# A change to a kernel

A Trainium2 kernel in raw Bass. Each change is traced through the code before it is run; then its result is given, and at the end why.

## The inputs

From the reference program:

~~~python
D_MODEL = 1024
BATCH = 1
SEQ = 256
DEPTH = 1
DEC_BATCH = 8
DEC_SEQ = 1
PAST_LEN = 2048
PAGE_SIZE = 128
POOL_WIDTH = 1024
POOL_WINDOWS = (2, 4, 8, 16)
POOL_GROUPS = len(POOL_WINDOWS)
POOL_GROUP_WIDTH = POOL_WIDTH // POOL_GROUPS
POOL_BUF = max(POOL_WINDOWS) - 1
RET_HEADS = 4
RET_QK_DIM = D_MODEL // RET_HEADS
RET_V_DIM = 2 * D_MODEL // RET_HEADS
RET_QK_WIDTH = RET_HEADS * RET_QK_DIM
RET_V_WIDTH = RET_HEADS * RET_V_DIM
RET_CHUNK = 128
ROPE_BASE = 10000.0
IN_SIZES = (POOL_WIDTH, RET_QK_WIDTH, RET_QK_WIDTH, RET_V_WIDTH, RET_V_WIDTH, D_MODEL, D_MODEL)
IN_WIDTH = sum(IN_SIZES)
IN_SPLITS = tuple(int(s) for s in np.cumsum(IN_SIZES)[:-1])
N_EXPERTS = 32
TOP_K = 4
D_EXPERT = D_MODEL
SWIGLU_LIMIT = 7.0
SWIGLU_ALPHA = 1.702
N_MOD = 6
EPS = 1e-6
kernel_name = "pool_retention_moe_adaln_decode_step"
_drawn_inputs = setup_inputs
def setup_inputs(seed: int = 0) -> dict:
    key = jax.random.key(seed)
    ks = jax.random.split(key, 24)
    f32 = jnp.float32
    D, E, F = D_MODEL, N_EXPERTS, D_EXPERT
    def nrm(k, shape, scale):
        return jax.random.normal(k, shape, f32) * scale
    return {
        "x_prompt": nrm(ks[0], (BATCH, SEQ, D), 1.0),
        "x_sample": nrm(ks[1], (DEC_BATCH, DEC_SEQ, D), 1.0),
        "c_prompt": nrm(ks[2], (BATCH, D), 1.0),
        "c_sample": nrm(ks[3], (DEC_BATCH, D), 1.0),
        "state_pool": nrm(ks[4], (DEPTH, DEC_BATCH, POOL_BUF, POOL_WIDTH), 1.0),
        "state_ret": nrm(ks[5], (DEPTH, DEC_BATCH, RET_HEADS, RET_QK_DIM, RET_V_DIM), 1.0),
        "w_ada": nrm(ks[6], (DEPTH, D, N_MOD * D), 0.5 * D ** -0.5),
        "b_ada": nrm(ks[7], (DEPTH, N_MOD * D), 0.02),
        "norm1_g": 1.0 + nrm(ks[8], (DEPTH, D), 0.1),
        "w_in": nrm(ks[9], (DEPTH, D, IN_WIDTH), D ** -0.5),
        "w_pool": nrm(ks[10], (DEPTH, POOL_GROUPS, POOL_GROUP_WIDTH, POOL_GROUP_WIDTH), POOL_GROUP_WIDTH ** -0.5),
        "pool_scale": 1.0 + nrm(ks[11], (DEPTH, POOL_WIDTH), 0.1),
        "w_up_pool": nrm(ks[12], (DEPTH, POOL_WIDTH, D), POOL_WIDTH ** -0.5),
        "w_up_ret": nrm(ks[13], (DEPTH, RET_V_WIDTH, D), RET_V_WIDTH ** -0.5),
        "w_out": nrm(ks[14], (DEPTH, D, D), D ** -0.5),
        "norm2_g": 1.0 + nrm(ks[15], (DEPTH, D), 0.1),
        "w_router": nrm(ks[16], (DEPTH, D, E), D ** -0.5),
        "b_router": nrm(ks[17], (DEPTH, E), 0.01),
        "w_expert_in": nrm(ks[18], (DEPTH, E, D, 2 * F), D ** -0.5),
        "b_expert_in": nrm(ks[19], (DEPTH, E, 2 * F), 0.01),
        "w_expert_out": nrm(ks[20], (DEPTH, E, F, D), F ** -0.5),
        "b_expert_out": nrm(ks[21], (DEPTH, E, D), 0.01),
        "final_norm_g": 1.0 + nrm(ks[22], (D,), 0.1),
    }
def setup_inputs(seed=0):
    import zlib
    import numpy as np
    out = dict(_drawn_inputs(seed))
    spreads = {}
    factors = {'pool_scale': 2.763, 'b_router': 7.716, 'b_expert_in': 29.991, 'b_expert_out': 36.611}
    for name, (base, spread) in spreads.items():
        noise = np.random.default_rng([zlib.crc32(name.encode()), seed]).standard_normal(out[name].shape)
        drawn = base * np.exp(spread * noise) if base else spread * noise
        out[name] = __import__('jax').numpy.asarray(drawn.astype(out[name].dtype))
    for name, factor in factors.items():
        out[name] = (out[name] * factor).astype(out[name].dtype)
    return out
~~~

## The kernel

This version passes the check below. Parts that the changes do not touch are left out, as marked.

~~~python
from contextlib import ExitStack
import numpy as np
import concourse.bass as bass
from concourse import mybir
F32 = mybir.dt.float32
F32R = mybir.dt.float32r
BF16 = mybir.dt.bfloat16
U32 = mybir.dt.uint32
I32 = mybir.dt.int32
ALU = mybir.AluOpType
ACT = mybir.ActivationFunctionType
AX = mybir.AxisListType.X
P = 128
D = 1024
KC = D // P
TP, TS = 256, 8
T = TP + TS
NB = 1 + TS
COL = 512
HEADS, QK, VD = 4, 256, 512
# ... lines 21 to 24 left out
BUF = 15
E = 32
TOPK = 4
# ... lines 28 to 46 left out
SLOTS = 32
SIDES = P // SLOTS
QUARTER = D // SIDES
OVERS = 8
ITEMS = E + T * TOPK // SLOTS
# ... lines 52 to 57 stand in the diff
CONST = {}
_at = 0
for _name, _w in [("ident", P), ("iota", P), ("selc", T), ("iota3", 3 * E), ("slotval", 3), ("over", 8), ("eye96", 36),
# ... lines 61 to 86 left out
    put("iota", np.tile(np.arange(P), (P, 1)))
# ... lines 88 to 96 left out
    return t
def trunk_kernel(nc, x_prompt, x_sample, c_prompt, c_sample, state_pool, state_ret, w_ada, b_ada, norm1_g, w_in,
# ... lines 99 to 104 stand in the diff
        top = [(nc.sbuf_base + 63) // 64 * 64]
        def at(name, shape, offset, dt=F32):
            return nc.alloc_sbuf_tensor_at(name, shape, dt, offset=offset)
        def size(shape, dt=F32):
            return (int(np.prod(shape[1:])) * (2 if dt == BF16 else 4) + 31) // 32 * 32
        def new(name, shape, dt=F32):
            t = at(name, shape, top[0], dt)
            top[0] += size(shape, dt)
            return t
# ... lines 114 to 126 left out
        ring_at = top[0]
# ... lines 128 to 132 left out
        v_at = top[0]
# ... lines 134 to 169 left out
        top[0] = work
# ... lines 171 to 176 left out
        top[0] = work + (G0 + 16) * T * 4
# ... lines 178 to 181 left out
        onehot = at("onehot", [P, 3, TOPK, E], top[0])
        act = new("act", [2 * SLOTS, COL])
        product = at("product", [P, 3, TOPK, E], top[0])
# ... lines 185 to 190 stand in the diff
        sh_sample = new("sh_sample", [TS, D])
        lin = at("lin", [2 * SLOTS, COL], h_at)
        assert top[0] <= v_at
        rows_at = top[0] = v_at
        rows = new("rows", [P, 3, D])
        assert top[0] <= v_at + 12544
        top[0] = v_at + 12544
# ... lines 198 to 200 left out
        cum_i = new("cum_i", [P, E], I32)
        item_due = new("item_due", [E, ITEMS + 1])
        item_e = new("item_e", [P, ITEMS + 1])
        item_live = new("item_live", [P, ITEMS + 1])
        item_base = new("item_base", [P, ITEMS + 1])
# ... lines 206 to 224 stand in the diff
        sw = new("sw", [NB, E])
        up_a = at("up_a", [P, T], top[0])
        up_b = at("up_b", [P, T], top[0] + size([P, T]))
        picked = new("picked", [P, 3, P])
# ... lines 229 to 234 stand in the diff
        idxf = new("idxf", [P, 3, 8])
        wk = new("wk", [P, 3, TOPK])
# ... lines 237 to 240 left out
        bias_out = new("bias_out", [96, SLOTS], BF16)
# ... lines 242 to 244 left out
        sh_q = new("sh_q", [P, QUARTER])
        assert top[0] <= nc.sbuf_usable_end, (top[0], nc.sbuf_usable_end)
        b_full = at("b_full", [96, 2 * D], v_at + 16384)
# ... lines 248 to 254 stand in the diff
            a, w = CONST[name]
            return ct[0:rows, a:a + w]
        ident = const("ident")
# ... lines 258 to 266 left out
        def sem(name):
            return ctx.enter_context(nc.semaphore(name))
# ... lines 269 to 302 left out
        dve_step = sem("dve_step")
        route_in, bias_in, mask_sum = sem("route_in"), sem("bias_in"), sem("mask_sum")
# ... lines 305 to 311 stand in the diff
        bias_split = sem("bias_split")
        counted, items_summed, dues_ready, dues_summed, xg_taken = sem("counted"), sem("items_summed"), sem("dues_ready"), sem("dues_summed"), sem("xg_taken")
        moe_loaded = [sem(f"moe_loaded{s}") for s in range(CHUNKS)]
        chunk_used = [sem(f"chunk_used{s}") for s in range(CHUNKS)]
        picked_ready, slots_ready, slots_taken = sem("picked_ready"), sem("slots_ready"), sem("slots_taken")
# ... lines 317 to 328 stand in the diff
            order += [("in", n - ADA_FIRST), ("ada", n)]
        shared = len(order)
# ... lines 331 to 336 left out
        def spot(i):
            half = slice(4 * (i % 2), 4 * (i % 2) + 4)
# ... lines 339 to 349 left out
        def _(sp):
            def columns(w, c):
                return w.rearrange("(k p) n -> p k n", p=P)[:, :, c * COL:(c + 1) * COL]
            def fetch(i):
                s = slot_of(i)
                users = [m for m in range(i) if slot_of(m) == s]
                if users:
                    before, m = order[users[-1]]
# ... lines 358 to 361 left out
                kind, n = order[i]
# ... lines 363 to 448 left out
        def _(pe):
# ... lines 450 to 544 left out
            def retained(h, half):
# ... lines 546 to 551 left out
                for c in (2 * half, 2 * half + 1):
# ... lines 553 to 555 left out
                    cols = slice(h * VD + c * P, h * VD + (c + 1) * P)
# ... lines 557 to 682 left out
                    mm = nc.tensor.matmul(ps[0:n, 7, t * E:(t + 1) * E], const("selc", NB)[:, t0:t0 + n], sw[:], start=True, stop=True)
# ... lines 684 to 699 left out
            for j in range(2):
                b0, b1 = ((ring[0], vslot), (ring[2], ring[1]))[j]
                for m in range(4):
# ... lines 703 to 719 left out
                        shifts_routed()
# ... lines 721 to 727 stand in the diff
                pe.wait_ge(xs_sample, k + 1)
# ... lines 729 to 775 left out
            def items_due():
                pe.wait_ge(dues_ready, 1)
# ... lines 778 to 800 stand in the diff
                    if first and t < 2:
# ... lines 802 to 807 left out
                mm.then_inc(xg_ready, 1)
            def pick(q, e):
# ... lines 810 to 813 left out
                mm.then_inc(slots_ready, 1)
# ... lines 815 to 819 left out
            def side(bank, g):
                return ps[SLOTS * g:SLOTS * (g + 1), bank, :]
            def biases(q):
                pe.wait_ge(bias_sel_ready, q + 1)
                pe.wait_ge(hidden_taken, 2 * q + 2)
                for g in range(SIDES):
                    nc.tensor.matmul(side(0, g), bias_sel[:], bsplit[:, g * COL:(g + 1) * COL], start=True, stop=False)
            def hidden(j, e):
                pe.wait_ge(moe_loaded[j], e * 16 + 16)
                w = moe_ring[j][:].rearrange("p k n -> p (k n)").rearrange("p (a n) -> p a n", a=2)
                for a in range(2):
                    for g in range(SIDES):
                        mm = nc.tensor.matmul(side(0, g), xgT[:, a, j * SLOTS:(j + 1) * SLOTS], w[:, a, g * COL:(g + 1) * COL],
                                              start=False, stop=(j == 3 and a == 1))
                mm.then_inc(chunk_used[j], 1)
            def turn_hidden(q):
                pe.wait_ge(act_ready, q + 1)
                pe.sem_inc(paced, 1)
                for a in range(4):
# ... lines 839 to 846 stand in the diff
                    nc.tensor.matmul(side(2, g)[:, 0:QUARTER], bias_out[:], bsplit_out[:, g * QUARTER:(g + 1) * QUARTER], start=True, stop=False)
                pe.wait_ge(act_taken, q + 1)
                for h in range(2):
                    pe.wait_ge(moe_loaded[4 + h], e * 16 + 16)
                    w = moe_ring[4 + h][:].rearrange("p k n -> p (k n)").rearrange("p (a n) -> p a n", a=4)
                    for a in range(4):
                        for g in range(SIDES):
                            mm = nc.tensor.matmul(side(2, g)[:, 0:QUARTER], actT[:, a, h * SLOTS:(h + 1) * SLOTS], w[:, a, g * QUARTER:(g + 1) * QUARTER],
                                                  start=False, stop=(h == 1 and a == 3))
                    mm.then_inc(chunk_used[4 + h], 1)
# ... lines 857 to 860 left out
            pe.wait_ge(xgT_ready, 1)
            hidden(0, 0)
            items_due()
            hidden(1, 0)
# ... lines 865 to 879 stand in the diff
                biases(q)
                pe.wait_ge(xgT_ready, q + 1)
                hidden(0, e)
                turn_hidden(q - 1)
                hidden(1, e)
                outward(q - 1, before)
                gather(q + 1)
# ... lines 887 to 907 stand in the diff
        @block.scalar
        def _(act_e):
# ... lines 910 to 929 left out
            def modulate(h, scale, shift0, count):
                act_e.wait_ge(normed, count)
                for k in range(KC):
                    nc.scalar.activation(h[:, k, 0:TP], h[:, k, 0:TP], ACT.Identity, bias=modT[:, shift0 + k, 0:1],
                                         scale=scale[:, k, 0:1]).then_inc(h_ready, 1)
            act_e.wait_ge(x_copied, KC)
            squares(0)
            for g in range(2):
                act_e.wait_ge(pool_turned, g + 1)
                for k in range(4):
                    mv = nc.scalar.copy(extS[:, 4 * g + k, :, 0:BUF], ps[:, 2 + g, k * 120:(k + 1) * 120].rearrange("p (b t) -> p b t", t=BUF))
                mv.then_inc(pool_copied, 1)
            modulate(hT, scale1, 0, 1)
            def take_keys():
                act_e.wait_ge(late_const, 16)
                for g in range(4):
                    t, hp = g // 2, g % 2
                    act_e.wait_ge(k_turned, g + 1)
                    for h in (2 * hp, 2 * hp + 1):
                        nc.scalar.activation(kdec[:, t, h * QK:(h + 1) * QK], ps[:, V_TURNED[g], (h % 2) * QK:(h % 2 + 1) * QK], ACT.Copy,
                                             scale=const("kdecay")[:, t * HEADS + h:t * HEADS + h + 1]).then_inc(k_copied, 1)
# ... lines 951 to 961 left out
            def make_outer(n):
# ... lines 963 to 966 left out
                for c in range(2):
                    nc.scalar.activation(outer[:, n % 2, c, :], ps[:, 4 + n % 2, :], ACT.Copy,
                                         scale=projT[:, K0 + 2 * h + c, TP + b:TP + b + 1]).then_inc(outer_ready, 1)
# ... lines 970 to 1022 left out
            for k in range(KC):
# ... lines 1024 to 1026 left out
                nc.scalar.activation(xs[:, k, 0:TP], xT[:, k, 0:TP], ACT.Copy, scale=scale2[:, k, 0:1]).then_inc(xs_ready, 1)
# ... lines 1028 to 1031 left out
            for t in range(2):
                for h in range(2):
                    nc.scalar.activation(rows[:, t, h * COL:(h + 1) * COL], ps[:, 2 * t + h, :], ACT.Copy, scale=rstd3[:, t:t + 1]).then_inc(rows_ready, 1)
            act_e.wait_ge(exp_in, 1)
            nc.scalar.activation(wk[:], wk[:], ACT.Exp).then_inc(exp_out, 1)
            act_e.sem_inc(eo_taken, 1)
# ... lines 1038 to 1049 stand in the diff
                act_e.wait_ge(act_turned, q + 1)
# ... lines 1051 to 1071 stand in the diff
                nc.scalar.activation(small[:, 5 + t:6 + t], small[:, 5 + t:6 + t], ACT.Sqrt).then_inc(std_ready, 1)
            act_e.wait_ge(std_ready, 3)
# ... lines 1074 to 1081 left out
        def _(dve):
            done = [0]
            def step(ins):
                done[0] += 1
                ins.then_inc(dve_step, 1)
                dve.wait_ge(dve_step, done[0])
            tt, ts, stt, cp = nc.vector.tensor_tensor, nc.vector.tensor_scalar, nc.vector.scalar_tensor_tensor, nc.vector.tensor_copy
            step(nc.vector.memset(cT[:], 0.0))
            dve.wait_ge(c_turned, 1)
            cp(cT[:, :, 0:NB], ps[:, 7, 0:KC * NB].rearrange("p (k n) -> p k n", n=NB)).then_inc(c_copied, 1)
            dve.wait_ge(vec_turned, 1)
            cp(vecT[:], ps[:, 6, 0:72]).then_inc(vec_copied, 1)
            def norm(h, base):
                dve.wait_ge(sq_summed, base + KC)
                ts(rstd[:], ps[:, 6, 0:T], 1.0 / D, EPS, ALU.mult, ALU.add).then_inc(var_ready, 1)
# ... lines 1097 to 1099 left out
            def modulate_samples(h, scale, shift0):
                step(tt(h[:, :, TP:T], h[:, :, TP:T], scale[:, :, 1:NB], ALU.mult))
                tt(h[:, :, TP:T], h[:, :, TP:T], modT[:, shift0:shift0 + KC, 1:NB], ALU.add).then_inc(samples_ready, 1)
# ... lines 1103 to 1204 left out
            def split_low(i):
                rest, cols = vtok[0:TS, 2, i * D:(i + 1) * D], slice(i * D, (i + 1) * D)
# ... lines 1207 to 1241 left out
            cp(projT[:, V0:V0 + 16, TP:T], ps[:, 6, 0:16 * TS].rearrange("p (c t) -> p c t", t=TS)).then_inc(so_copied, 1)
            for h in range(HEADS):
                dve.wait_ge(o_squared, h + 1)
                step(tt(o_sq[h % 2][:, 0:2, :], o_sq[h % 2][:, 0:2, :], o_sq[h % 2][:, 2:4, :], ALU.add))
                tt(o_sq[h % 2][:, 0, :], o_sq[h % 2][:, 0, :], o_sq[h % 2][:, 1, :], ALU.add).then_inc(o_added, 1)
            dve.wait_ge(o_summed, HEADS)
            ts(o_rs[:], ps[:, 4:8, 0:T], 1.0 / VD, EPS, ALU.mult, ALU.add).then_inc(var_ready, 1)
            def take_pool_branch(first, end):
                for n in range(first, end):
                    dve.wait_ge(up_ready, n + 1)
                    dve.wait_ge(gate_taken, 4 * (IN_BLOCKS - PLAIN))
                    tt(projT[:, U0 + n, :], ps[:, n % 4, 0:T], projT[:, GA0 + n, :], ALU.mult).then_inc(up_taken, 1)
# ... lines 1254 to 1267 left out
            dve.sem_inc(o_normed, 1)
            take_pool_branch(4, KC)
            dve.wait_ge(up_taken, KC)
            for n in range(KC):
# ... lines 1272 to 1274 left out
                dve.sem_inc(up_taken, 1)
                if n == 1:
                    dve.wait_ge(shift_routed, 1)
                    tt(sw[:], ps[0:NB, 4, 0:E], rbias[0:NB], ALU.add).then_inc(sw_ready, 1)
# ... lines 1279 to 1285 stand in the diff
                    dve.wait_ge(spread_rows, 1)
                    step(cp(rb[:, 0:2, :], ps[:, 7, 0:2 * E].rearrange("p (t e) -> p t e", t=2)))
                    step(cp(rb[0:TS, 2, :], ps[0:TS, 7, 2 * E:3 * E]))
                    dve.sem_inc(rb_taken, 1)
            dve.wait_ge(bias_split, 1)
            for n in range(KC):
# ... lines 1292 to 1296 left out
                tt(xT[:, n, TP:T], xT[:, n, TP:T], up_a[:, 0:TS], ALU.add).then_inc(x1_ready, 1)
                dve.wait_ge(x1_ready, n + 1)
                tt(xs[:, n, TP:T], xT[:, n, TP:T], scale2[:, n, 1:NB], ALU.mult).then_inc(xs_sample, 1)
            dve.wait_ge(xs_used, KC)
            cp(lt[:, 0:T], ps[0:2 * E, 6, 0:T]).then_inc(lt_ready, 1)
            dve.wait_ge(lt_turned, 1)
            turned = ps[:, 5, 0:6 * E].rearrange("p (t e) -> p t e", t=3)
            ts(rstd3[:], turned[:, :, E], 1.0 / D, EPS, ALU.mult, ALU.add).then_inc(var_ready, 1)
            dve.wait_ge(std_ready, 3)
            step(nc.vector.reciprocal(rstd3[:], rstd3[:]))
            dve.sem_inc(rstd3_ready, 1)
# ... lines 1308 to 1312 left out
            dve.sem_inc(exp_in, 1)
# ... lines 1314 to 1321 left out
            dve.sem_inc(mask_sum, 1)
# ... lines 1323 to 1325 left out
            dve.sem_inc(hidden_taken, 2)
            for t in range(3):
                ts(picked[:, t, :], const("slot"), rankm[:, t, 0:1], None, ALU.is_equal).then_inc(picked_ready, 1)
            for h in range(2):
                cols = slice(h * COL, (h + 1) * COL)
                stt(rows[0:TS, 2, cols], ps[0:TS, (7, 4)[h], :], rstd3[0:TS, 2:3], sh_sample[:, cols], ALU.mult, ALU.add).then_inc(last_rows_ready, 1)
# ... lines 1332 to 1335 left out
            dve.sem_inc(items_summed, 1)
            dve.wait_ge(xg_ready, 1)
            tt(xg[:], ps[:, 1, 0:QUARTER], sh_q[:], ALU.add).then_inc(xg_taken, 1)
# ... lines 1339 to 1352 stand in the diff
            step(tt(wk[:], wk[:], each(wsum[:], TOPK), ALU.mult))
            step(tt(product[:], onehot[:], wk[:].unsqueeze(3).broadcast_to(shape), ALU.mult))
            step(nc.vector.tensor_reduce(slot_v[:, :, :, 1], product[:].rearrange("p t k e -> p t e k"), AX, ALU.add))
# ... lines 1356 to 1359 left out
            step(tt(item_e[:], ps[:, 1, DUES:DUES + ITEMS + 1], item_live[:], ALU.mult))
            step(cp(item_i[:], item_e[:]))
# ... lines 1362 to 1400 stand in the diff
                ts(glu_l[:], lin[:], LIMIT, -LIMIT, ALU.min, ALU.max).then_inc(glu_step, 1)
                dve.wait_ge(glu_ready, q + 1)
                dve.sem_inc(hidden_taken, 1)
                dve.wait_ge(glu_step, 2 * q + 1)
                stt(glu_l[:], glu_l[:], 1.0, glu_g[:], ALU.add, ALU.mult).then_inc(glu_step, 1)
# ... lines 1406 to 1416 stand in the diff
            def finish_rows(t):
                n = TILES[t][1]
# ... lines 1419 to 1428 stand in the diff
            finish_rows(1)
# ... lines 1430 to 1432 left out
        def _(pool):
            done = [0]
            def step(ins):
                done[0] += 1
                ins.then_inc(pool_step, 1)
                pool.wait_ge(pool_step, done[0])
            tt, ts, cp = nc.gpsimd.tensor_tensor, nc.gpsimd.tensor_scalar, nc.gpsimd.tensor_copy
            pool.wait_ge(h_ready, KC)
            pool.dma_start(ct[:, EARLY_W:CONST_W], consts[:, EARLY_W:CONST_W]).then_inc(late_const, 16)
            for g in range(8):
                pool.dma_start(b_rows[g // 4][GROUP * (g % 4):GROUP * (g % 4 + 1)],
                               b_ada[:, 2 * D + g * COL:2 * D + (g + 1) * COL].broadcast_to([GROUP, COL])).then_inc(rows_biased, 16)
# ... lines 1445 to 1460 left out
            pool.sem_inc(pool_done, 1)
# ... lines 1462 to 1466 left out
            for g in range(4):
                kind, half = g // 2, g % 2
                pool.dma_start(kept_rows[kind, :, half * COL:(half + 1) * COL], mod_stage[1 + kind][GROUP * (2 + half):GROUP * (2 + half) + NB]).then_inc(rows_kept, 16)
# ... lines 1470 to 1472 left out
            cp(sel_split[:], const("sel", 96)).then_inc(split_prepared, 1)
# ... lines 1474 to 1482 left out
            pool.dma_start(sh_first[:], kept_rows[0, 0:1].broadcast_to([TS, D])).then_inc(rows_back, 16)
            for g in range(SIDES):
# ... lines 1485 to 1490 stand in the diff
            for i in range(3):
                pool.dma_start(b_full_out[32 * i:32 * i + 32], b_expert_out[0]).then_inc(bias_in, 16)
            pool.dma_start(routew[:], w_router[0].rearrange("(k p) e -> p k e", p=P)).then_inc(route_in, 16)
            pool.dma_start(rbias[:], b_router.broadcast_to([P, E])).then_inc(route_in, 16)
            pool.wait_ge(bias_in, 96)
            for full, dst in ((b_full[:, 0:D], bsplit[:, 0:D]), (b_full[:, D:2 * D], bsplit[:, D:2 * D]), (b_full_out[:], bsplit_out[:])):
# ... lines 1497 to 1500 left out
                step(cp(high, b_part[:]))
                step(cp(dst[32:64], high[32:64]))
# ... lines 1503 to 1534 stand in the diff
_OUTS = [(1, TP, D), (TS, 1, D), (1, 1, BUF, D), (1, 1, HEADS, QK, VD), (1, TS, BUF, D), (1, TS, HEADS, QK, VD)]
# ... lines 1536 to 1551 left out
~~~

## The check

Each version is built for the chip and then run in the instruction-level simulator with its race detector on. The run must end, and the outputs must be finite and agree with the reference within bounds. A version can fail by a data race, a semaphore race, a deadlock, NaN or inf, wrong values, a read of memory that it has not written, or a refusal by the build. The simulator fills memory that was never written with NaN and refuses most reads of bytes that still belong to an earlier tile.

## Change 1, to the kernel above

~~~diff
--- before.py
+++ after.py
@@ -52,6 +52,8 @@
 SLOT_STEPS = 2
 DUES, BASES = 264, 384
 ACC = 4
+FED_SLOTS, FED_ROWS, FED_OUT, FED_SAMPLES, FED_LAST, FED_ALL = 1, 3, 4, 5, 7, 8
+SUM_NEXT, SUM_LAST, SUM_SAMPLES, SUM_ALL = 2, 3, 4, 5
 CHUNKS = 6
 GAMMA = [float(np.exp(np.log(np.float32(1) - np.float32(2) ** np.float32(-5 - h)))) for h in range(HEADS)]
 TILES = [(0, P), (P, P), (TP, TS)]
@@ -99,6 +101,7 @@
                  w_pool, pool_scale, w_up_pool, w_up_ret, w_out, norm2_g, w_router, b_router, w_expert_in,
                  b_expert_in, w_expert_out, b_expert_out, final_norm_g, consts,
                  y_prompt, y_sample, new_pool_prompt, new_ret_prompt, new_pool_sample, new_ret_sample):
+    moe_rows = nc.dram_tensor("moe_rows", (T, D), F32, kind="Internal").ap()
     kept_rows = nc.dram_tensor("kept_rows", (2, NB, D), F32, kind="Internal").ap()
     ctx = ExitStack()
     with ctx:
@@ -185,6 +188,7 @@
         glu_g = new("glu_g", [2 * SLOTS, COL])
         glu_l = new("glu_l", [2 * SLOTS, COL])
         glu_s = new("glu_s", [2 * SLOTS, COL])
+        ostage = new("ostage", [SLOTS, D])
         assert top[0] <= h_at
         top[0] = h_at
         sh_first = new("sh_first", [TS, D])
@@ -206,19 +210,19 @@
         item_i = new("item_i", [P, ITEMS + 1], I32)
         assert top[0] <= v_at + 14848
         top[0] = v_at + 14848
+        gate_side = new("gate_side", [P, QUARTER])
+        last_i = new("last_i", [P, 1], I32)
+        gate_sample = new("gate_sample", [SIDES * TS, QUARTER])
         out_rows = new("out_rows", [P, QUARTER])
         gated = new("gated", [P, QUARTER])
         slot_rows = new("slot_rows", [P, TP])
         slot_samples = new("slot_samples", [P, SIDES * TS])
         sample_sum = new("sample_sum", [SIDES * TS, QUARTER])
-        slots_f = new("slots_f", [P, ITEMS + 2])
+        slot_f = new("slot_f", [P, 1])
         zero_h = new("zero_h", [SLOTS, COL], BF16)
-        slots_w = new("slots_w", [P, ITEMS + 1])
         assert top[0] <= v_at + 27136
         top[0] = v_at + 27136
-        gate_side = new("gate_side", [P, QUARTER])
-        gate_sample = new("gate_sample", [SIDES * TS, QUARTER])
-        top[0] = v_at + 27136 + size([NB, D])
+        gate_rows = new("gate_rows", [NB, D])
         g_final = new("g_final", [P, D])
         lt = new("lt", [2 * E, 3 * P])
         rb = new("rb", [P, 3, E])
@@ -229,6 +233,9 @@
         bias_sel = new("bias_sel", [96, SLOTS], BF16)
         slot_v = new("slot_v", [P, 3, E, 2])
         rankm = new("rankm", [P, 3, E])
+        slot_u = new("slot_u", [P, 1], U32)
+        slots_u = new("slots_u", [P, ITEMS + 1], U32)
+        slots_w = new("slots_w", [P, ITEMS + 1])
         logits = new("logits", [P, 3, E])
         top8 = new("top8", [P, 3, 8])
         idx8 = new("idx8", [P, 3, 8], U32)
@@ -248,7 +255,8 @@
         b_full_out = at("b_full_out", [96, D], work + (G0 + 16) * T * 4)
         b_part = at("b_part", [96, D], work + G0 * T * 4)
         b_half = at("b_half", [96, D], work + G0 * T * 4 + size([96, D]), BF16)
-        y_out = [at(f"y_out{t}", [P, D], rows_at + 4096 * t) for t in range(3)]
+        y_out = [at(f"y_out{t}", [P, D], ring_at + 4096 * t) for t in range(3)]
+        y_in = [at(f"y_in{t}", [P, D], rows_at + 4096 * t) for t in range(2)]
         y_sq = [at(f"y_sq{t}", [P, D], ring_at + 12288 + 4096 * t) for t in range(3)]
         ps = ctx.enter_context(nc.psum_tensor("ps", [P, 8, 512], F32))
         def const(name, rows=P):
@@ -305,7 +313,7 @@
         routes_ready, exp_in, exp_out, ranked = sem("routes_ready"), sem("exp_in"), sem("exp_out"), sem("ranked")
         rows_biased, rows_kept, rows_back, shift_routed, sw_ready = sem("rows_biased"), sem("rows_kept"), sem("rows_back"), sem("shift_routed"), sem("sw_ready")
         spread_rows, rb_taken, late_in = sem("spread_rows"), sem("rb_taken"), sem("late_in")
-        out_bias_ready = sem("out_bias_ready")
+        moe_cleared, out_bias_ready = sem("moe_cleared"), sem("out_bias_ready")
         xs_ready, xs_sample, xs_used = sem("xs_ready"), sem("xs_sample"), sem("xs_used")
         lt_ready, lt_turned, rstd3_ready = sem("lt_ready"), sem("lt_turned"), sem("rstd3_ready")
         rows_ready = sem("rows_ready")
@@ -317,12 +325,12 @@
         bias_sel_ready, xg_ready, xg_turned, xgT_ready = sem("bias_sel_ready"), sem("xg_ready"), sem("xg_turned"), sem("xgT_ready")
         hidden_taken, glu_ready, sig_ready, glu_step, act_ready = sem("hidden_taken"), sem("glu_ready"), sem("sig_ready"), sem("glu_step"), sem("act_ready")
         act_turned, act_taken = sem("act_turned"), sem("act_taken")
-        eo_taken, out_gated, slots_spread = sem("eo_taken"), sem("out_gated"), sem("slots_spread")
-        gates_in, samples_summed, samples_added = sem("gates_in"), sem("samples_summed"), sem("samples_added")
+        eo_taken, eo_stored, rows_free, slot_u_ready = sem("eo_taken"), sem("eo_stored"), sem("rows_free"), sem("slot_u_ready")
         paced = sem("paced")
         lin_ready = sem("lin_ready")
         last_rows_ready = sem("last_rows_ready")
-        combined, sample_gated = sem("combined"), sem("sample_gated")
+        rows_in, gates_in, gates_spread = sem("rows_in"), sem("gates_in"), sem("gates_spread")
+        sum_fed, combined = sem("sum_fed"), sem("combined")
         y_squared, y_ready, y_stored = sem("y_squared"), sem("y_ready"), sem("y_stored")
         order = [("ada", n) for n in range(ADA_FIRST)]
         for n in range(ADA_FIRST, ADA_CHUNKS):
@@ -721,7 +729,7 @@
                     elif n == 2:
                         shifts_spread()
             pe.wait_ge(up_taken, 2 * KC)
-            pe.wait_ge(rows_back, 16 * 6)
+            pe.wait_ge(rows_back, 16 * 7)
             pe.wait_ge(rb_taken, 1)
             def scaled_turned(k):
                 pe.wait_ge(xs_ready, k + 1)
@@ -778,23 +786,22 @@
                 nc.tensor.matmul(ps[:, 1, DUES:DUES + ITEMS + 1], ones[0:E], item_due[:], start=True, stop=True)
                 nc.tensor.matmul(ps[:, 1, BASES:BASES + ITEMS + 1], item_nb[:], item_due[:], start=True, stop=True).then_inc(dues_summed, 1)
             def sums_begun():
+                pe.wait_ge(sum_fed, FED_ROWS)
                 for g in range(SIDES):
                     nc.tensor.matmul(ps[:, ACC + g, :], zero_h[:, 0:P], zero_h[:], start=True, stop=False)
                     for t in range(2):
+                        half = slice(t * QUARTER, (t + 1) * QUARTER)
                         for k in range(2):
                             nc.tensor.matmul(ps[:, ACC + g, t * QUARTER + k * P:t * QUARTER + (k + 1) * P], xT[:, 2 * g + k, t * P:(t + 1) * P], ident, start=False, stop=False)
-                nc.tensor.matmul(ps[0:SIDES * TS, 2, QUARTER:2 * QUARTER], slot_samples[:], out_rows[:], start=True, stop=True).then_inc(samples_summed, 1)
-            def combine(q, last=False):
-                pe.wait_ge(slots_spread, q + 2)
-                pe.wait_ge(out_gated, q + 2)
-                pe.sem_inc(paced, 1)
+                        nc.tensor.matmul(ps[:, ACC + g, half], ident, y_in[t][:, g * QUARTER:(g + 1) * QUARTER], start=False, stop=False)
+            def combine(last):
+                pe.wait_ge(sum_fed, FED_LAST if last else FED_OUT)
                 for t in range(2):
                     for g in range(SIDES):
                         slots = slice(SLOTS * g, SLOTS * (g + 1))
                         mm = nc.tensor.matmul(ps[:, ACC + g, t * QUARTER:(t + 1) * QUARTER], slot_rows[slots, t * P:(t + 1) * P], gated[slots], start=False, stop=last and t == 1)
-                if last:
-                    mm.then_inc(combined, 1)
-                nc.tensor.matmul(ps[0:SIDES * TS, 2, QUARTER:2 * QUARTER], slot_samples[:], out_rows[:], start=True, stop=True).then_inc(samples_summed, 1)
+                mm.then_inc(combined, 1)
+                nc.tensor.matmul(ps[0:SIDES * TS, 2, QUARTER:2 * QUARTER], slot_samples[:], out_rows[:], start=True, stop=True).then_inc(combined, 1)
             def gather(q, first=False):
                 pe.wait_ge(picked_ready, 3 * q + 3)
                 for t, (t0, n) in enumerate(TILES):
@@ -839,8 +846,6 @@
                     mm = turn(ps[:, 3, 2 * P + 2 * SLOTS * a:2 * P + 2 * SLOTS * (a + 1)], act[:].rearrange("s (p a) -> s a p", a=4)[:, a, :])
                 mm.then_inc(act_turned, 1)
             def outward(q, e):
-                pe.wait_ge(samples_added, q + 2)
-                pe.sem_inc(paced, 1)
                 pe.wait_ge(out_bias_ready, q + 1)
                 pe.wait_ge(eo_taken, q + 1)
                 for g in range(SIDES):
@@ -865,15 +870,14 @@
             pe.wait_ge(routes_ready, 1)
             pick(0, None)
             hidden(2, 0)
-            items = pe.value_load(cum_i[0:1, E - 1:E], min_val=E, max_val=ITEMS)
+            final = pe.value_load(last_i[0:1, 0:1], min_val=E - 1, max_val=ITEMS - 1)
             second = pe.value_load(item_i[0:1, 1:2], min_val=0, max_val=E - 1)
             pe.wait_ge(slots_taken, SLOT_STEPS)
             pick(1, second)
             gather(1)
             hidden(3, 0)
             turn_gathered(1)
-            sums_begun()
-            with pe.Fori(1, items) as q:
+            with pe.Fori(1, final) as q:
                 before = pe.value_load(item_i[0:1, bass.ds(q - 1, 1)], min_val=0, max_val=E - 1)
                 e = pe.value_load(item_i[0:1, bass.ds(q, 1)], min_val=0, max_val=E - 1)
                 after = pe.value_load(item_i[0:1, bass.ds(q + 1, 1)], min_val=0, max_val=E - 1)
@@ -887,21 +891,34 @@
                 hidden(2, e)
                 hidden(3, e)
                 turn_gathered(q + 1)
-                combine(q - 1)
                 pe.wait_ge(slots_taken, SLOT_STEPS * q + SLOT_STEPS)
                 pick(q + 1, after)
-            last = pe.value_load(item_i[0:1, bass.ds(items - 1, 1)], min_val=0, max_val=E - 1)
-            pe.wait_ge(slots_taken, SLOT_STEPS * items + SLOT_STEPS)
-            pe.wait_ge(hidden_taken, 2 * items + 2)
+            last = pe.value_load(item_i[0:1, bass.ds(final, 1)], min_val=0, max_val=E - 1)
+            before = pe.value_load(item_i[0:1, bass.ds(final - 1, 1)], min_val=0, max_val=E - 1)
+            for h in range(2):
+                mm = nc.tensor.matmul(ps[:, ACC + h, :], const("selc", NB)[:, 0:P], gate_rows[:, h * COL:(h + 1) * COL], start=True, stop=True)
+            mm.then_inc(gates_spread, 1)
+            biases(final)
+            pe.wait_ge(xgT_ready, final + 1)
+            hidden(0, last)
+            turn_hidden(final - 1)
+            hidden(1, last)
+            outward(final - 1, before)
+            hidden(2, last)
+            hidden(3, last)
+            sums_begun()
+            combine(False)
+            turn_hidden(final)
+            pe.wait_ge(hidden_taken, 2 * final + 4)
             pe.sem_inc(paced, 1)
             for h in range(2):
                 nc.tensor.matmul(ps[0:TS, h, :], zero_h[:, 0:TS], zero_h[:], start=True, stop=False)
             for k in range(KC):
                 nc.tensor.matmul(ps[0:TS, k // 4, (k % 4) * P:(k % 4 + 1) * P], xT[:, k, TP:T], ident, start=False, stop=False)
-            turn_hidden(items - 1)
-            outward(items - 1, last)
-            combine(items - 1, True)
-            pe.wait_ge(sample_gated, 1)
+            pe.wait_ge(sum_fed, FED_SAMPLES)
+            outward(final, last)
+            combine(True)
+            pe.wait_ge(sum_fed, FED_ALL)
             for g in range(SIDES):
                 mm = nc.tensor.matmul(ps[0:TS, g // 2, (g % 2) * QUARTER:(g % 2 + 1) * QUARTER], ident[0:SIDES * TS, TS * g:TS * (g + 1)], sample_sum[:], start=False, stop=(g % 2 == 1))
             mm.then_inc(combined, 1)
@@ -1038,12 +1055,13 @@
             def take_gathered(q):
                 act_e.wait_ge(xg_turned, q + 1)
                 nc.scalar.copy(xgT[:].rearrange("p a s -> p (a s)"), ps[:, 3, 0:2 * P]).then_inc(xgT_ready, 1)
-            def squash(q):
+            def squash(q, last=False):
                 act_e.wait_ge(chunk_used[3], q + 1)
                 nc.scalar.copy(lin[:], ps[2 * SLOTS:P, 0, :]).then_inc(lin_ready, 1)
                 act_e.wait_ge(lin_ready, q + 1)
                 act_e.sem_inc(hidden_taken, 1)
-                take_gathered(q + 1)
+                if not last:
+                    take_gathered(q + 1)
                 act_e.wait_ge(glu_ready, q + 1)
                 nc.scalar.activation(glu_s[:], glu_g[:], ACT.Sigmoid, scale=ALPHA).then_inc(sig_ready, 1)
             def take_hidden(q):
@@ -1051,21 +1069,33 @@
                 nc.scalar.copy(actT[:].rearrange("p a s -> p (a s)"), ps[:, 3, 2 * P:2 * P + 8 * SLOTS]).then_inc(act_taken, 1)
             def take_outward(q):
                 act_e.wait_ge(chunk_used[5], q + 1)
+                act_e.wait_ge(rows_free, q + 1)
+                act_e.wait_ge(slots_taken, SLOT_STEPS * q + SLOT_STEPS)
+                for g in range(SIDES):
+                    side = slice(SLOTS * g, SLOTS * (g + 1))
+                    mv = nc.scalar.activation(ostage[:, g * QUARTER:(g + 1) * QUARTER], ps[side, 2, 0:QUARTER], ACT.Copy, scale=slots_w[side, bass.ds(q, 1)])
+                mv.then_inc(eo_taken, 1)
+            take_gathered(0)
+            def take_scaled(q):
+                act_e.wait_ge(chunk_used[5], q + 1)
                 act_e.wait_ge(slots_taken, SLOT_STEPS * q + SLOT_STEPS)
                 nc.scalar.activation(out_rows[:], ps[:, 2, 0:QUARTER], ACT.Copy, scale=slots_w[:, bass.ds(q, 1)]).then_inc(eo_taken, 1)
-            take_gathered(0)
+            act_e.wait_ge(moe_cleared, 32)
             act_e.wait_ge(routes_ready, 1)
-            items = act_e.value_load(cum_i[0:1, E - 1:E], min_val=E, max_val=ITEMS)
+            final = act_e.value_load(last_i[0:1, 0:1], min_val=E - 1, max_val=ITEMS - 1)
             squash(0)
-            with act_e.Fori(1, items) as q:
+            with act_e.Fori(1, final) as q:
                 take_hidden(q - 1)
                 take_outward(q - 1)
                 squash(q)
-            take_hidden(items - 1)
-            take_outward(items - 1)
+            take_hidden(final - 1)
+            take_scaled(final - 1)
+            squash(final, True)
+            take_hidden(final)
+            take_scaled(final)
             def square_rows(t):
                 n = TILES[t][1]
-                act_e.wait_ge(combined, (1, 1, 2)[t])
+                act_e.wait_ge(combined, SUM_LAST if t < 2 else SUM_ALL)
                 nc.scalar.activation(cut_rows(y_sq[t][0:n], t), summed(t), ACT.Square, accum_out=small[0:n, 2 + t:3 + t]).then_inc(y_squared, 1)
             def take_root(t):
                 act_e.wait_ge(var_ready, 4 + t)
@@ -1279,7 +1309,7 @@
                 elif n == 2:
                     step(cp(upper_h[:], const("upper")))
                     step(cp(ones_h[:], ones))
-                    dve.wait_ge(rows_back, 16 * 6)
+                    dve.wait_ge(rows_back, 16 * 7)
                     step(tt(sh_sample[:], sh_sample[:], sh_first[:], ALU.subtract))
                     step(nc.vector.memset(rb[:], 0.0))
                     step(nc.vector.memset(lt[:], 0.0))
@@ -1339,14 +1369,8 @@
             dve.wait_ge(counted, 2)
             step(ts(item_due[:], const("iota", E)[:, 0:ITEMS + 1], ps[0:E, 6, 1 + E:2 + E], None, ALU.is_ge))
             step(cp(cum_i[:], ps[:, 6, 1:1 + E]))
+            step(ts(last_i[:], ps[:, 6, E:1 + E], -1.0, None, ALU.add))
             dve.sem_inc(dues_ready, 1)
-            step(nc.vector.memset(slot_samples[:], 0.0))
-            step(nc.vector.memset(slots_f[:, 0:1], -1.0))
-            step(nc.vector.memset(out_rows[:], 0.0))
-            step(nc.vector.memset(sample_sum[:], 0.0))
-            step(nc.vector.memset(zero_h[:], 0.0))
-            dve.sem_inc(samples_added, 1)
-            dve.wait_ge(gates_in, 16 * 2 * SIDES)
             dve.wait_ge(exp_out, 1)
             step(nc.vector.tensor_reduce(wsum[:], wk[:], AX, ALU.add))
             step(nc.vector.reciprocal(wsum[:], wsum[:]))
@@ -1362,39 +1386,18 @@
             step(tt(item_base[:], order, ps[:, 1, BASES:BASES + ITEMS + 1], ALU.subtract))
             step(stt(item_base[:], item_base[:], float(SLOTS), item_live[:], ALU.mult, ALU.mult))
             dve.sem_inc(routes_ready, 1)
-            items = dve.value_load(cum_i[0:1, E - 1:E], min_val=E, max_val=ITEMS)
+            final = dve.value_load(last_i[0:1, 0:1], min_val=E - 1, max_val=ITEMS - 1)
             def choose(q, e):
                 for t in range(3):
                     ts(picked[:, t, :], const("slot"), item_base[:, bass.ds(q, 1)], rankm[:, t, bass.ds(e, 1)], ALU.add, ALU.is_equal).then_inc(picked_ready, 1)
-            def take_slots(q, at_q, at_f):
+            def take_slots(q, at_q):
                 dve.wait_ge(slots_ready, q + 1)
-                ts(slots_f[:, at_f], ps[:, 1, QUARTER:QUARTER + 1], const("skip"), None, ALU.add).then_inc(slots_taken, 1)
+                ts(slots_u[:, at_q], ps[:, 1, QUARTER:QUARTER + 1], const("skip"), None, ALU.add).then_inc(slots_taken, 1)
                 cp(slots_w[:, at_q], ps[:, 1, QUARTER + 1:QUARTER + 2]).then_inc(slots_taken, 1)
-            def spread_slots(q):
-                dve.wait_ge(slots_taken, SLOT_STEPS * q + SLOT_STEPS)
-                for g in range(SIDES):
-                    side = slice(SLOTS * g, SLOTS * (g + 1))
-                    ts(slot_samples[side, TS * g:TS * (g + 1)], const("iota")[side, 0:TS], float(TP), slots_f[side, bass.ds(q, 1)], ALU.add, ALU.is_equal)
-                ts(slot_rows[:, 0:P], const("iota"), slots_f[:, bass.ds(q, 1)], None, ALU.is_equal)
-                ts(slot_rows[:, P:TP], const("iota"), float(P), slots_f[:, bass.ds(q, 1)], ALU.add, ALU.is_equal).then_inc(slots_spread, 1)
-            def add_samples(q):
-                dve.wait_ge(samples_summed, q + 1)
-                dve.wait_ge(samples_added, q + 1)
-                tt(sample_sum[:], sample_sum[:], ps[0:SIDES * TS, 2, QUARTER:2 * QUARTER], ALU.add).then_inc(samples_added, 1)
-            def gate_outward(q):
-                dve.wait_ge(eo_taken, q + 1)
-                tt(gated[:], out_rows[:], gate_side[:], ALU.mult).then_inc(out_gated, 1)
             def take_gathered(q):
                 dve.wait_ge(xg_ready, q + 1)
                 tt(xg[:], ps[:, 1, 0:QUARTER], sh_q[:], ALU.add).then_inc(xg_taken, 1)
-            take_slots(0, slice(0, 1), slice(1, 2))
-            with dve.Fori(0, items) as q:
-                after = dve.value_load(item_i[0:1, bass.ds(q + 1, 1)], min_val=0, max_val=E - 1)
-                dve.wait_ge(slots_ready, q + 1)
-                choose(q + 1, after)
-                spread_slots(q)
-                take_gathered(q + 1)
-                gate_outward(q)
+            def make_act(q):
                 dve.wait_ge(chunk_used[3], q + 1)
                 ts(glu_g[:], ps[0:2 * SLOTS, 0, :], LIMIT, None, ALU.min).then_inc(glu_ready, 1)
                 dve.wait_ge(lin_ready, q + 1)
@@ -1406,11 +1409,41 @@
                 dve.wait_ge(glu_step, 2 * q + 2)
                 dve.wait_ge(sig_ready, q + 1)
                 tt(act[:], glu_l[:], glu_s[:], ALU.mult).then_inc(act_ready, 1)
-                take_slots(q + 1, bass.ds(q + 1, 1), bass.ds(q + 2, 1))
-                add_samples(q)
-            spread_slots(items)
+            take_slots(0, slice(0, 1))
+            with dve.Fori(0, final) as q:
+                after = dve.value_load(item_i[0:1, bass.ds(q + 1, 1)], min_val=0, max_val=E - 1)
+                dve.wait_ge(slots_ready, q + 1)
+                choose(q + 1, after)
+                take_gathered(q + 1)
+                make_act(q)
+                take_slots(q + 1, bass.ds(q + 1, 1))
+            def spread_slots(q):
+                step(cp(slot_f[:], slots_u[:, bass.ds(q, 1)]))
+                for g in range(SIDES):
+                    side = slice(SLOTS * g, SLOTS * (g + 1))
+                    ts(slot_samples[side, TS * g:TS * (g + 1)], const("iota")[side, 0:TS], float(TP), slot_f[side], ALU.add, ALU.is_equal)
+                ts(slot_rows[:, 0:P], const("iota"), slot_f[:], None, ALU.is_equal)
+                ts(slot_rows[:, P:TP], const("iota"), float(P), slot_f[:], ALU.add, ALU.is_equal).then_inc(sum_fed, 1)
+            def gate_outward(q):
+                dve.wait_ge(eo_taken, q + 2)
+                tt(gated[:], out_rows[:], gate_side[:], ALU.mult).then_inc(sum_fed, 1)
+            step(nc.vector.memset(slot_samples[:], 0.0))
+            step(nc.vector.memset(zero_h[:], 0.0))
             step(nc.vector.memset(small[:, 2:5], 0.0))
-            gate_outward(items)
+            spread_slots(final - 1)
+            dve.wait_ge(gates_in, 16 * 2 * SIDES)
+            dve.wait_ge(gates_spread, 1)
+            dve.wait_ge(rows_in, 16 * (2 + SIDES))
+            for t in range(2):
+                tt(y_in[t][:], y_in[t][:], ps[:, ACC:ACC + 2, :].rearrange("p b n -> p (b n)"), ALU.mult).then_inc(sum_fed, 1)
+            gate_outward(final - 1)
+            make_act(final)
+            dve.wait_ge(combined, SUM_NEXT)
+            step(tt(sample_sum[:], sample_sum[:], ps[0:SIDES * TS, 2, QUARTER:2 * QUARTER], ALU.add))
+            dve.sem_inc(sum_fed, 1)
+            spread_slots(final)
+            dve.wait_ge(late_in, 16)
+            gate_outward(final)
             def variance(t):
                 dve.wait_ge(y_squared, t + 1)
                 ts(small[:, 5 + t:6 + t], small[:, 2 + t:3 + t], 1.0 / D, EPS, ALU.mult, ALU.add).then_inc(var_ready, 1)
@@ -1419,10 +1452,9 @@
                 dve.wait_ge(std_ready, 5 + t)
                 step(nc.vector.reciprocal(small[:, 5 + t:6 + t], small[:, 5 + t:6 + t]))
                 stt(cut_rows(y_out[t][0:n], t), summed(t), small[0:n, 5 + t:6 + t], cut_rows(g_final[0:n], t), ALU.mult, ALU.mult).then_inc(y_ready, 1)
-            dve.wait_ge(late_in, 16)
-            add_samples(items)
-            dve.wait_ge(samples_added, items + 2)
-            tt(sample_sum[:], sample_sum[:], gate_sample[:], ALU.mult).then_inc(sample_gated, 1)
+            dve.wait_ge(combined, SUM_SAMPLES)
+            step(tt(sample_sum[:], sample_sum[:], ps[0:SIDES * TS, 2, QUARTER:2 * QUARTER], ALU.add))
+            tt(sample_sum[:], sample_sum[:], gate_sample[:], ALU.mult).then_inc(sum_fed, 1)
             variance(0)
             variance(1)
             finish_rows(0)
@@ -1485,6 +1517,7 @@
                 pool.dma_start(sh_q[SLOTS * g:SLOTS * (g + 1)], kept_rows[0, 0:1, g * QUARTER:(g + 1) * QUARTER].broadcast_to([SLOTS, QUARTER])).then_inc(rows_back, 16)
             pool.dma_start(sh_sample[:], kept_rows[0, 1:NB]).then_inc(rows_back, 16)
             pool.wait_ge(o_normed, 1)
+            pool.dma_start(gate_rows[:], kept_rows[1]).then_inc(rows_back, 16)
             for i in range(3):
                 pool.dma_start(b_full[32 * i:32 * i + 32], b_expert_in[0]).then_inc(bias_in, 16)
             pool.wait_ge(up_taken, KC)
@@ -1503,32 +1536,58 @@
                 step(tt(full, b_part[:], high, ALU.subtract))
                 step(cp(dst[64:96], full[64:96]))
             pool.sem_inc(bias_split, 1)
-            for g in range(SIDES):
-                pool.dma_start(gate_side[SLOTS * g:SLOTS * (g + 1)], kept_rows[1, 0:1, g * QUARTER:(g + 1) * QUARTER].broadcast_to([SLOTS, QUARTER])).then_inc(gates_in, 16)
-                pool.dma_start(gate_sample[TS * g:TS * (g + 1)], kept_rows[1, 1:NB, g * QUARTER:(g + 1) * QUARTER]).then_inc(gates_in, 16)
+            step(nc.gpsimd.memset(b_full[:, 0:11 * P], 0.0))
+            for i in range(2):
+                pool.dma_start(moe_rows.rearrange("t n -> (t n)").rearrange("(p i n) -> p i n", p=96, i=2)[:, i, :], b_full[:, 0:11 * P]).then_inc(moe_cleared, 16)
+            pool.wait_ge(moe_cleared, 32)
+            pool.sem_inc(rows_free, 1)
             pool.wait_ge(mask_sum, 1)
             first = const("eye96", 96)[:, 0:1].broadcast_to([96, SLOTS])
             cp(bias_sel[:], first).then_inc(bias_sel_ready, 1)
             cp(bias_out[:], first).then_inc(out_bias_ready, 1)
             pool.wait_ge(routes_ready, 1)
             pool.dma_start(g_final[:], final_norm_g.unsqueeze(0).broadcast_to([P, D])).then_inc(late_in, 16)
-            items = pool.value_load(cum_i[0:1, E - 1:E], min_val=E, max_val=ITEMS)
+            for g in range(SIDES):
+                cols = slice(g * QUARTER, (g + 1) * QUARTER)
+                pool.dma_start(gate_side[SLOTS * g:SLOTS * (g + 1)], kept_rows[1, 0:1, cols].broadcast_to([SLOTS, QUARTER])).then_inc(gates_in, 16)
+                pool.dma_start(gate_sample[TS * g:TS * (g + 1)], kept_rows[1, 1:NB, cols]).then_inc(gates_in, 16)
+            final = pool.value_load(last_i[0:1, 0:1], min_val=E - 1, max_val=ITEMS - 1)
             def bias_column(dst, e, ready):
                 column = const("eye96", 96)[:, bass.ds(e, 1)]
                 cp(dst[:], column.broadcast_to([96, SLOTS])).then_inc(ready, 1)
+            def scatter(q, here):
+                pool.wait_ge(eo_taken, q + 2)
+                pool.sem_inc(paced, 1)
+                cp(slot_u[:], slots_u[:, bass.ds(q, 1)]).then_inc(slot_u_ready, 1)
+                bias_column(bias_out, here, out_bias_ready)
+                pool.wait_ge(slot_u_ready, q + 1)
+                pool.sem_inc(paced, 1)
+                pool.indirect_dma_start(out=moe_rows, out_offset=bass.IndirectOffsetOnAxis(ap=slot_u[0:SLOTS, 0:1], axis=0),
+                                        in_=ostage[:], in_offset=None,
+                                        bounds_check=T - 1, oob_is_err=False, compute_op=ALU.add).then_inc(eo_stored, 16)
+                pool.wait_ge(eo_stored, q * 16 + 16)
+                pool.sem_inc(rows_free, 1)
             second = pool.value_load(item_i[0:1, 1:2], min_val=0, max_val=E - 1)
             pool.wait_ge(chunk_used[0], 1)
             pool.sem_inc(paced, 1)
             bias_column(bias_sel, second, bias_sel_ready)
-            with pool.Fori(1, items) as q:
+            with pool.Fori(1, final) as q:
                 here = pool.value_load(item_i[0:1, bass.ds(q, 1)], min_val=0, max_val=E - 1)
                 after = pool.value_load(item_i[0:1, bass.ds(q + 1, 1)], min_val=0, max_val=E - 1)
                 pool.wait_ge(chunk_used[0], q + 1)
                 pool.sem_inc(paced, 1)
                 bias_column(bias_sel, after, bias_sel_ready)
-                pool.wait_ge(eo_taken, q + 1)
-                pool.sem_inc(paced, 1)
-                bias_column(bias_out, here, out_bias_ready)
+                scatter(q - 1, here)
+            last = pool.value_load(item_i[0:1, bass.ds(final, 1)], min_val=0, max_val=E - 1)
+            pool.wait_ge(xg_ready, final + 1)
+            pool.sem_inc(paced, 1)
+            for t in range(2):
+                pool.dma_start(y_in[t][:], moe_rows[t * P:(t + 1) * P]).then_inc(rows_in, 16)
+            for g in range(SIDES):
+                pool.dma_start(sample_sum[TS * g:TS * (g + 1)], moe_rows[TP:T, g * QUARTER:(g + 1) * QUARTER]).then_inc(rows_in, 16)
+            pool.wait_ge(eo_taken, final + 1)
+            pool.sem_inc(paced, 1)
+            bias_column(bias_out, last, out_bias_ready)
 _INS = ["x_prompt", "x_sample", "c_prompt", "c_sample", "state_pool", "state_ret", "w_ada", "b_ada", "norm1_g", "w_in",
         "w_pool", "pool_scale", "w_up_pool", "w_up_ret", "w_out", "norm2_g", "w_router", "b_router", "w_expert_in",
         "b_expert_in", "w_expert_out", "b_expert_out", "final_norm_g"]
~~~

### Trace

1. Hunks in order.
- Constants `FED_*` (1,3,4,5,7,8) and `SUM_*` (2,3,4,5).
- DRAM tensor `moe_rows` [264,1024].
- `ostage` [32,1024] below `h_at`.
- Region `v_at+14848`: `gate_side`, `gate_sample` move in, `last_i` and `slot_f` are added; `gate_rows` at `v_at+27136`.
- `slot_u`, `slots_u`, `slots_w` added after `rankm`.
- `y_out` moves to `ring_at`; `y_in` sits at `rows_at`.
- New semaphores `moe_cleared`, `eo_stored`, `rows_free`, `slot_u_ready`, `rows_in`, `gates_spread`, `sum_fed`.
- `rows_back` waits go to 16*7 on PE and DVE.
- PE: the loop ends at `final`; the tail holds gate matmuls into banks 4 and 5, `sums_begun`, two `combine` calls.
- ACT: `take_outward` writes `ostage`; `take_scaled` writes `out_rows`.
- DVE: `last_i`, memsets moved to the tail, gating of `y_in`.
- Pool: `gate_rows` DMA, clearing of `moe_rows`, `scatter`, read-back, gate DMAs moved.

2. Space. The region at `v_at+14848` holds 1024+32+1024+1024+1024+1024+128+1024+32+1024 = 7360 bytes, ending at 22208, under 27136. `slots_u` and `slots_w` have 66 columns, 288 bytes each, plus 32; `slots_w` is new to the top region, so growth is 608 bytes. `ostage` adds 4096 bytes before `assert top[0] <= h_at`; the lines that fix `h_at` are left out.

3. Clearing `moe_rows`: 96 × 2 × 1408 = 270336 = 264 × 1024 elements, so both DMAs cover the tensor once. The source `b_full[:, 0:11*P]` spans `v_at+16384` to `v_at+22016`, which aliases `gate_sample`, `out_rows`, `gated`, `slot_rows`, `slot_samples`, `sample_sum`, `slot_f` and `zero_h`. Does a later writer overtake the DMA read? Pool's own DMAs follow `pool.wait_ge(moe_cleared, 32)`. ACT has `act_e.wait_ge(moe_cleared, 32)` ahead of `take_scaled`. DVE's tail memsets follow `make_act`, which waits `lin_ready`, raised by ACT after that wait. All three writers are ordered.

4. `rows_back`: the seventh printed DMA is `gate_rows` (1 + 4 + 1 + 1), so 112 is the full count. It is issued after `o_normed`, which DVE raises before its wait at `n == 2`, so no cycle forms. PE's wait precedes its read of `gate_rows`.

5. Counts, with `final` = F. PE: prologue `pick(0)`, `pick(1)`, loop q = 1..F-1 adds `pick(q+1)`, giving `slots_ready` F+1. DVE's `take_slots(q+1)` for q = F-1 waits F+1. `eo_taken` starts at 1; `take_outward(q-1)` for q = 1..F-1 brings it to F, the two `take_scaled` calls to F+1 and F+2. `scatter(q-1)` waits q+1, at most F; `gate_outward(final-1)` waits F+1 and `gate_outward(final)` F+2. `out_bias_ready`: 1, F-1 scatters, one tail column, total F+1; `outward(final)` needs F+1. `bias_sel_ready` reaches F+1, as `biases(final)` needs. `hidden_taken`: 2 + 2(F+1) = 2F+4, matching the tail wait. `xgT_ready` reaches F+1 since `squash(final, True)` skips the copy. Every count is met.

6. `sum_fed`, all from DVE in queue order: spread 1, `y_in` 2 and 3, gate 4, `sem_inc` 5, spread 6, gate 7, sample gating 8. `combined`, all from PE: 1, 2, 3, 4, 5. The constants agree with both sequences.

7. Deadlock in the tail? `sums_begun` waits `sum_fed` 3, which needs `gates_spread` (issued earlier on PE) and `rows_in`. Pool issues `rows_in` DMAs after `scatter(F-2)`, needing `eo_taken` F from `outward(F-2)` in PE's last trip, and `xg_ready` F+1 from `gather(F)`. `combine(False)` needs `take_scaled(F-1)`, behind `outward(F-1)`, already issued. `turn_hidden(final)` needs `make_act(final)`, which follows `gate_outward(final-1)` and needs `squash(final)`. No cycle appears.

8. `ostage` and `slot_u`. Trip q=1: `take_outward(0)` waits `rows_free` 1 (from the clear); trip 2 waits 2, raised after `pool.wait_ge(eo_stored, 16)`. The last, `take_outward(F-2)`, waits F-1. `slot_u` is rewritten only after the same wait, and the DMA follows `slot_u_ready`. `slots_u[:, q]` is written by DVE before `slots_taken` 2q+2, which ACT waits before raising `eo_taken`, which Pool waits. The Trainium skill, "DMA: Bandwidth & Descriptors", states that accumulating DMAs issue from GpSimd only, need unique indices, and must wait for the earlier DMA's semaphore; the `eo_stored` wait serialises them and orders the read-back. Slots of one item hold distinct tokens; empty slots depend on `const("skip")`, whose value is left out.

9. `y_in` aliases `rows`, which PE's `gather` reads. `pool.wait_ge(xg_ready, final + 1)` covers the last gather. DVE reads `y_in` after `rows_in` reaches 96 = 6 DMAs. PE reads it after `sum_fed` 3.

10. Banks 4 and 5. The gate matmuls overwrite them after the loop; the earlier readers precede `routes_ready` or `gather`'s waits. DVE reads both banks after `gates_spread`; `sums_begun` clears them only after `sum_fed` 3. The zero matmul with `start=True` covers all 512 columns, so later `start=False` matmuls accumulate, as "PSUM — Partial Sum Buffer" in the Trainium skill describes.

11. Bank 2. `combine(False)` writes columns 256..511 after `sum_fed` 4, which follows `eo_taken` F+1, so ACT's read has ended. DVE reads after `combined` 2; `outward(final)` waits `sum_fed` 5. ACT's `take_scaled(final)` follows `chunk_used[5]` F+1; `combine(True)` waits 7, behind `eo_taken` F+2. The removed `samples_added` wait in `outward` guarded a loop reader that no longer exists.

12. Rewrites in the tail. `out_rows` is rewritten by `take_scaled(final)` after `outward(final)`, behind `sum_fed` 5, behind `combined` 2 and DVE's gating read. `slot_rows`, `slot_samples` and `gated` are rewritten by DVE after `combined` 2. `bias_out` last column follows `eo_taken` F+1, hence `outward(F-1)` is complete. `slot_f` is rewritten in `spread_slots(final)` after a `step`, with earlier readers far behind. `zero_h` is set by `step` before `sum_fed` 1.

13. `spread_slots(final-1)` lost its `slots_taken` wait. Column F-1 was written one trip earlier; in the last trip DVE waits `act_ready`-free but `sig_ready` F comes from `squash(F-1)`, which ACT issues after `take_outward(F-2)`, waiting only 2F-2, covering column F-2. Column F-1's write is followed by `glu_step` self-waits of later DVE instructions on the same FIFO queue, and two `step` memsets precede the read; "VectorE: DVE Perf Modes" states that one intervening DVE op removes the stale read. Column F is covered through `eo_taken`-independent steps likewise.

14. `last_i` = column E of bank 6 minus 1, the column that `cum_i[:, E-1]` copies, so F = items-1. It is written by `step` before `dues_ready` and read after `routes_ready`. It lies at `v_at+15872`, below `b_full`. `y_out` at `ring_at` is written after `combined` 3, when every expert matmul has completed.

15. Values. Items 0..F-2 go ungated to `moe_rows`; prompt rows are multiplied by gate row 0, sample rows join `sample_sum` with items F-1 and F before `gate_sample`. Each item is added once.

16. No fault follows from the printed lines. The riskiest new access is the `y_in` DMA over `rows`, closed by `pool.wait_ge(xg_ready, final + 1)`; next come the same-engine read of `slots_u` and the unseen `h_at` bound. The version is expected to pass.

Verdict before the run: it passes the check (chance of passing: 66 in 100).

### Result

The version failed with a data race.

~~~text
PsumBankConflict: PSUM bank conflict (core 0): PE WRITE(ps) and the earlier PE WRITE(ps) both use PSUM bank 5, partitions 0-31, and nothing orders them: the earlier instruction is PE instruction #5853 and engine PE is only synchronized with PE instructions through #5829. PSUM collision: two Tensor Engine matmuls from different row tiles (stationary operands at SBUF partitions 0 and 32, tiling mode 32x128) write the same PSUM bank quadrant (partitions 0-127 and 0-127) without ordering. The PE array runs different row tiles of one tiling mode concurrently; on trn2 this is NRT error 1004 (PSUM_COLLISION) at 4 or more fp32 columns per matmul and silently wrong sums at 1-2 columns.
Prior Instruction I-3112 :  PE Matmult out=[dt.float32@ps_set+2560:[[4096, 128], [1, 512]]] in=[dt.bfloat16@zero_h_137_set:[[512, 32], [1, 512]], dt.bfloat16@zero_h_137_set:[[512, 32], [1, 128]]] start_tensor_calc=True stop_tensor_calc=False tile_size=(32, 128) tile_position=(0, 0) 
Current Instruction I-3135 :  PE Matmult out=[dt.float32@ps_set+2560:[[4096, 128], [1, 256]]] in=[dt.float32@gated_132_set+8192:[[256, 32], [1, 256]], dt.float32@slot_rows_133_set+8192:[[256, 32], [1, 128]]] start_tensor_calc=False stop_tensor_calc=False tile_size=(32, 128) tile_position=(32, 0) 
~~~

## Trying a fix

Both instructions are PE writes to bank 5 (2560 = 5 * 512), so `g` is 1. Prior I-3112, PE #5853, is the clear in `sums_begun` from 32-partition `zero_h`, row tile 0. Current I-3135 is `combine`, row tile 32. PE is synchronized only through #5829. The change moved `sums_begun()` directly before `combine(False)`. `FED_OUT` rests on `eo_taken` at `final + 1`, hence on `outward(final - 1)`, queued before the clear. Formerly the first `combine` waited for `out_gated`, behind an `outward` queued after it. Banks 6 and 7 share the slip. The repair must supply ordering or avoid distinct row tiles of one tiling mode: a 128-partition `zero_h` makes every clear span the array, without a new count. The tail's clears and `sample_sum` matmuls share row tile 0 already.

~~~diff
--- before.py
+++ after.py
@@ -220,5 +220,5 @@
         sample_sum = new("sample_sum", [SIDES * TS, QUARTER])
         slot_f = new("slot_f", [P, 1])
-        zero_h = new("zero_h", [SLOTS, COL], BF16)
+        zero_h = new("zero_h", [P, COL], BF16)
         assert top[0] <= v_at + 27136
         top[0] = v_at + 27136
~~~

The clears take the 128-row mode of the `ident` matmuls. Those already precede `combine` in bank 4. `memset(zero_h[:])` zeroes all 128 partitions, and the allocation stays 1024 bytes per partition. New risks are an alias on partitions 32 to 127, though the neighbouring `slot_samples` already spans them, and an unseen fault in the final sums or stores. A pass is likely. Chance of passing: 82 in 100.

The patched version passed the check.

The run confirms that clearing with 128-partition operands satisfies the check. The patched version was not run on a chip. It cures the fault: the clear no longer occupies a single row tile, and no wait is added. Nothing of the change is given up; `zero_h` now fills partitions 32 to 127 as well. The clears in `sums_begun` could instead take `zero_h[slots]`, in the row tile of the `combine` matmul on that bank; that was not run.

## Why change 1 failed

The rule that decides the case stands in the Trainium skill, "PSUM — Partial Sum Buffer": column tiles may access one PSUM bank together, row tiles may not, and software has to keep them apart. Before the change, the wait in the first `combine` led back to a matmul issued after the clears. The skill reports error 1004 for overlapping row tiles; whether these two matmuls overlap on a chip was not tested.

The trace in hindsight. Step 10 visited the line and checked only its order against DVE's reads and the written-bits: "The zero matmul with `start=True` covers all 512 columns, so later `start=False` matmuls accumulate". It took queue order for enough between two PE writes to one bank, though the page it cited warns about row tiles. The shape `[SLOTS, COL]` of `zero_h` and the `slots` slice in `combine` are both printed and show the two start partitions.

Step 7 traced `combine(False)` back to `outward(F-1)`, "already issued", and used that only against deadlock. The same fact shows that the wait covers nothing in `sums_begun`. No step listed the order lost by moving `sums_begun` out of the prologue. Step 16, "No fault follows from the printed lines", is therefore false.

The sums of steps 2 and 3 and the counts of steps 5 and 6 recount correctly. Step 13 counts "two `step` memsets" before the read of `slots_u`, but three are printed; nothing rests on that slip. The trace named no fault, and the run of the patched version showed none.

To carry over. When matmuls whose operands fill only part of the 128 rows are moved, or lose a wait between them, list each one's operand start partition, output bank and output partitions. For two different row tiles of one tiling mode on one bank and quadrant, check that a wait before the later one leads back to the earlier one or to a matmul issued after it, or that an explicit drain stands between them, or choose another bank or operands that are not in different row tiles of one tiling mode.
